# A change to a kernel

A Trainium2 kernel in raw Bass. Each change is traced through the code before it is run; then its result is given, and at the end why.

## The inputs

From the reference program:

~~~python
D_MODEL = 1024
BATCH = 1
SEQ = 256
DEPTH = 2
N_MIXERS = 2
D_FF = 4 * D_MODEL
RMS_EPS = 1e-6
NEG_INF = -1e30
GDN_HEADS = D_MODEL // 128
GDN_DK = 128
GDN_DV = 128
GDN_CONV = 5
GDN_CHUNK = 64
GDN_QKV = GDN_HEADS * (2 * GDN_DK + GDN_DV)
GDN_IN = GDN_QKV + GDN_HEADS * GDN_DV + 4 * GDN_HEADS
DSWA_CONFIGS = ((128, 1), (512, 4), (2048, 16))
DSWA_HEADS_PER_GROUP = 6
DSWA_HEAD_DIM = 64
DSWA_HEADS = len(DSWA_CONFIGS) * DSWA_HEADS_PER_GROUP
DSWA_WIDTH = DSWA_HEADS * DSWA_HEAD_DIM
REL_BUCKETS = 32
REL_MAX_DIST = 1024
N_LAYERS_A = (DEPTH + 1) // 2
N_LAYERS_B = DEPTH // 2
N_HEADS_MLA = 8
QK_NOPE = 64
QK_ROPE = 32
V_HEAD = 64
Q_RANK = 384
KV_RANK = 256
ROPE_THETA = 10000.0
Q_BLOCK = 128
MLA_WIDTH = N_HEADS_MLA * V_HEAD
POOL_WINDOWS = (2, 4, 8, 16)
POOL_GROUPS = 4
POOL_GROUP = 128
POOL_WIDTH = POOL_GROUPS * POOL_GROUP
POOL_OUT_GROUP = D_MODEL // POOL_GROUPS
CONV_HEADS = 8
CONV_HEAD_DIM = 64
CONV_WIDTH = CONV_HEADS * CONV_HEAD_DIM
CONV_K = 3
def setup_inputs(seed=0):
    out = dict(first_inputs(seed))
    for name, value in second_inputs(seed + 1).items():
        if name != "x":
            out[name + "_2"] = value
    return out
def setup_inputs(seed=0):
    import zlib
    import numpy as np
    out = dict(_drawn_inputs(seed))
    spreads = {}
    factors = {'rel_bias': 5.699,
     'gdn_norm_w': 3.651,
     'b_mod_2': 3.316,
     'b_gate_2': 8.0,
     'q_norm_g_2': 8.0,
     'w_uq_2': 2.718,
     'kv_norm_g_2': 8.0,
     'pool_scale_2': 5.067,
     'norm2_g_2': 3.663}
    for name, (base, spread) in spreads.items():
        noise = np.random.default_rng([zlib.crc32(name.encode()), seed]).standard_normal(out[name].shape)
        drawn = base * np.exp(spread * noise) if base else spread * noise
        out[name] = __import__('jax').numpy.asarray(drawn.astype(out[name].dtype))
    for name, factor in factors.items():
        out[name] = (out[name] * factor).astype(out[name].dtype)
    return out
~~~

## The kernel

This version passes the check below. Parts that the changes do not touch are left out, as marked.

~~~python
from contextlib import ExitStack
import math
import numpy as np
import concourse.bass as bass
from concourse import mybir
ALU = mybir.AluOpType
ACT = mybir.ActivationFunctionType
F32 = mybir.dt.float32
F32R = mybir.dt.float32r
I32 = mybir.dt.int32
U32 = mybir.dt.uint32
U8 = mybir.dt.uint8
AX = mybir.AxisListType.X
P = 128
D = 1024
KC = D // P
T = 256
TT = T // P
# ... lines 19 to 34 left out
NE, CAP, FF = 16, 32, 1024
# ... lines 36 to 57 left out
U_SEC = 79
# ... lines 59 to 61 left out
SEC_TURNS = SEC_UNITS // RING
(V_CQ, V_KV, V_PU, V_CX, V_CC, V_CB, V_UQ, V_UKV, V_OA, V_GL, V_OC, V_OUT, V_MOE) = (
    0, 1, 2, 3, 4, 5, 6, 7, 13, (8, 9, 11, 12, 14, 15), 10, 16, 18)
# ... lines 65 to 86 left out
def constants():
# ... lines 88 to 104 left out
    pm = np.zeros((4, T, T), np.float32)
    for g, w in enumerate((2, 4, 8, 16)):
        lo, hi = np.clip(t - w // 2, 0, T - 1), np.clip(t + w // 2 - 1, 0, T - 1)
        inside = (t[None] >= lo[:, None]) & (t[None] <= hi[:, None])
        pm[g] = inside / (hi - lo + 1).astype(np.float32)[:, None] - np.eye(T, dtype=np.float32)
    pool = pm.transpose(2, 0, 1).reshape(TT, P, 4, T).transpose(1, 0, 2, 3)
# ... lines 111 to 121 left out
def program(nc, A, out, stop=None):
    with ExitStack() as ctx:
        sb = lambda n, s, d=F32: ctx.enter_context(nc.sbuf_tensor(n, s, d))
        sems = {}
        def sem(n):
            if n not in sems:
                sems[n] = ctx.enter_context(nc.semaphore(n))
            return sems[n]
        PS = ctx.enter_context(nc.psum_tensor("psum", [P, 8, 512], F32))
        def both(name, shape):
            with nc.sbuf_tensor(name, shape, F32) as plain:
                pass
            return plain, sb(name + "_r", shape, F32R)
        slots = [both(f"ring{i}", [P, SLOT]) for i in range(RING)]
        ring, ring_r = [s[0] for s in slots], [s[1] for s in slots]
        X = sb("x_resid", [P, TT, D])
        XN, XN_R = both("x_normed", [P, TT, D])
        HT, HT_R = both("h_featmajor", [P, KC, T])
        base = sb("base", [P, 2 * P + 18])
        COLS = sb("param_cols", [P, 4 * P])
# ... lines 142 to 148 stand in the diff
        COS, SIN, ANG, KRD = (sb(n, [P, TT, 16])[:] for n in ("rotary_cos", "rotary_sin", "angles", "turns"))
        POSF = sb("pos_f", [P, TT])[:]
        marks = sb("block_masks", [P, NMASK], U8)
        rel_dram = nc.dram_tensor("rel_scratch", [NTRI, TT, 4, T], F32, kind="Internal").ap()
        ident, ones = base[:, 0:P], base[:, P:2 * P]
        freq, tokid = base[:, 2 * P:2 * P + 16], base[:, 2 * P + 16:2 * P + 18]
        class Carve:
            def __init__(self, at=0):
                self.at = at
            def __call__(self, *shape, parts=P):
                n = int(np.prod(shape))
                v = ar[0:parts, self.at:self.at + n]
# ... lines 161 to 232 left out
        WR = c(KC, NE)
# ... lines 234 to 255 left out
        MSM = c(MH, 2); MNM = c(MH, 2); SS2 = c(4); VAR2 = c(4); RS2 = c(4)
# ... lines 257 to 289 left out
        SCL = sb("norm_scale", [P, KC])[:]
        BIA = sb("norm_shift", [P, KC])[:]
# ... lines 292 to 310 left out
        def colof(name, i):
            return COLS[:, COL[name] + i:COL[name] + i + 1]
# ... lines 313 to 315 left out
        def _(sp):
# ... lines 317 to 322 left out
            def dump(n):
                sp.wait_ge(sem("x_ready"), n)
                sp.dma_start(out[0].rearrange("(t p) d -> p t d", p=P), X[:]).then_inc(sem("out_stored"), 16)
# ... lines 326 to 338 left out
            sp.dma_start(X[:], A["x"][0].rearrange("(t p) d -> p t d", p=P)).then_inc(sem("x_in"), 16)
# ... lines 340 to 376 left out
            sp.wait_ge(sem("x_ready"), 1)
# ... lines 378 to 388 left out
            sp.wait_ge(sem("x_ready"), 3)
# ... lines 390 to 394 left out
            with sp.Fori(0, NL) as L:
                tu = L * SEC_TURNS
# ... lines 397 to 402 left out
                sp.wait_ge(sem("x_ready"), L * 2 + 5)
                sp.dma_start(WPOOL, one(A["w_pool_2"]).rearrange("g c n -> c g n")).then_inc(sem("side_in"), 16)
                sp.dma_start(WR, pmajor(one(A["w_router_2"]))).then_inc(sem("side_in"), 16)
# ... lines 406 to 415 left out
                for u in range(2):
                    ld(V_OUT + u, halves(one(A["w_out_2"]), u))
                with sp.Fori(0, NE) as e:
                    two = lambda ap: one(ap)[bass.ds(e, 1)][0]
                    for m, name in enumerate(("w_gate_2", "w_up_2")):
                        for u in range(2):
                            load(U_SEC + V_MOE + 2 * m + u, pmajor(two(A[name]))[:, 4 * u:4 * u + 4, :], tu + e)
                    for u in range(2):
                        load(U_SEC + V_MOE + 4 + u, two(A["w_down_2"])[u * 512:(u + 1) * 512, :].rearrange("(j p r) n -> p j (r n)", p=P, r=2), tu + e)
            sp.wait_ge(sem("x_ready"), 9)
            sp.dma_start(FGR2, A["final_g_2"].rearrange("(a d) -> a d", a=1).partition_broadcast(P)[:, 0]).then_inc(sem("fgr_in"), 16)
            for t in range(TT):
                sp.wait_ge(sem("x_ready"), t + 1 + 9)
                sp.dma_start(out[0, t * P:(t + 1) * P, :], X[:, t, :]).then_inc(sem("out_stored"), 16)
            sp.wait_ge(sem("out_stored"), 16 * TT)
        def spent(eng, n, turns=0):
            eng.wait_ge(w_free[n % RING], turns + (n // RING + 1))
        def W(n, b, parts=P):
            a = SLOT // b
            return ring[n % RING][0:parts, 0:a * b].rearrange("p (a b) -> p a b", b=b)
# ... lines 436 to 440 left out
        def qkv_piece(eng, ch):
            if ch % 4 == 3:
                spent(eng, U_QKV + ch // 4)
# ... lines 444 to 446 left out
        def _(pe):
            mm = nc.tensor.matmul
            def by_rows(t):
                return XN[:, t, :].rearrange("p (q k) -> p k q", k=KC)
            def used(ins, n):
                ins.then_inc(w_free[n % RING], 1)
            def norm(k, pm=False):
                pe.wait_ge(sem("xn0"), k + 1)
                for t in range(TT):
                    if t == 1:
                        pe.wait_ge(sem("xn1"), k + 1)
                    for dc in range(KC):
                        o = pair(4 + dc // 2, P)[:, (dc % 2) * 2 + t]
                        ins = nc.tensor.transpose(o, by_rows(t)[:, dc] if pm else XN[:, t, dc * P:(dc + 1) * P], ident)
# ... lines 461 to 471 stand in the diff
                    spent(pe, MOD_UNITS[g])
                if m >= 1:
                    pe.wait_ge(sem("mod_out"), m)
                for k in range(KC):
                    ins = nc.tensor.transpose(pair(b + k // 4, P)[:, k % 4], MA[m % 2].rearrange("p (q k) -> p k q", k=KC)[:, k], ident)
                ins.then_inc(sem("mod_mm"), 1)
            pe.wait_ge(sem("params_in"), 16 + 16 * sum(len(g) for g in ROWS))
            for n, group in enumerate(ROWS):
                cnt = sum(x for _, x in group)
                ins = nc.tensor.transpose(PS[:, 3, n * P:n * P + cnt], XN[0:cnt, 1, n * P:(n + 1) * P], ident[0:cnt, 0:cnt])
            ins.then_inc(sem("cols_psum"), 1)
            norm(0)
            normed(0)
            def qkv(ch):
# ... lines 486 to 490 left out
                for k in range(KC):
                    ins = mm(bank(ch % 4, T), W(n, 512)[:, k, (ch % 4) * P:(ch % 4 + 1) * P], HT[:, k, :],
# ... lines 493 to 497 left out
            def turn(ch):
# ... lines 499 to 505 left out
                for t in range(TT):
                    ins = nc.tensor.transpose(PS[:, 4 + ch % 2, t * P:(t + 1) * P], src[:, t * P:(t + 1) * P], ident)
# ... lines 508 to 514 left out
            def gate_step(it, k):
# ... lines 516 to 518 left out
                ins = mm(bank(3), HT[:, k, t * P:(t + 1) * P], W(U_Z + u, 512)[:, k, :],
# ... lines 520 to 549 left out
            for it in range(4):
# ... lines 551 to 636 left out
                if it == 3:
                    for t in range(TT):
                        pe.wait_ge(sem("y_ready"), t + 1)
                        for dc in range(4):
                            ins = nc.tensor.transpose(pair(4 + t, P)[:, dc], YA[:, t, dc * P:(dc + 1) * P], ident)
# ... lines 642 to 658 left out
            for b in range(4):
# ... lines 660 to 664 left out
                for kk in range(4):
                    ins = mm(bank(b), Z[:, t, kk * P:(kk + 1) * P], W(U_GOUT, D)[:, kk, h * 512:(h + 1) * 512],
                             start=kk == 0, stop=False, skip_group_check=True)
            used(ins, U_GOUT)
            for t in range(TT):
                pe.wait_ge(sem("y_ready"), 2 + t + 1)
                for dc in range(4):
                    ins = nc.tensor.transpose(pair(4 + t, P)[:, dc], YB[:, t, dc * P:(dc + 1) * P], ident)
            ins.then_inc(sem("y_turned"), 1)
            pe.wait_ge(sem("y_back"), 4)
            def rows_product(n, turns, lhs, first, last):
                full(pe, n, turns)
                cnt = lhs.shape[1]
                order = [(kk, b) for b in range(4) for kk in range(cnt)]
                for kk, b in order:
# ... lines 680 to 686 stand in the diff
            if stop == "gdn":
                return
            def mlp(l, k_norm):
                def parts(i, hf):
# ... lines 691 to 697 left out
                def up(u, t, b):
# ... lines 699 to 702 left out
                    for hf in range(2):
                        wh, wl = parts(i, hf)
                        for kk in range(4):
                            k = 4 * hf + kk
                            if u == 0:
                                pe.wait_ge(sem("ht_ready"), 24 * l + 8 + 8 * t + k + 1)
                            c = slice(kk * 512, (kk + 1) * 512)
# ... lines 710 to 716 left out
                def down(u, first, last, m=None):
                    i = down_unit(u)
                    if last:
                        halves_ = [parts(i, 0), parts(i, 1)]
                        order = [(b, k) for b in range(4) for k in range(4)]
                    else:
                        halves_ = [parts(i, 0), None]
                        order = [(b, k) for k in range(4) for b in range(4)]
                    for b, k in order:
                        t, h = b // 2, b % 2
                        if halves_[k // 2] is None:
                            halves_[1] = parts(i, 1)
                        wh, wl = halves_[k // 2]
# ... lines 730 to 736 stand in the diff
                        if (b, k) == (3, 1) and m is not None:
                            mod_cols(m)
                    used(ins, mlp_unit(l, i))
                def turn(u):
# ... lines 741 to 743 left out
                    for t in range(TT):
                        for cc in range(4):
                            ins = nc.tensor.transpose(pair(6 + cc // 2, P)[:, (cc % 2) * 2 + t], RL[u % 2][:, t, cc * P:(cc + 1) * P], ident)
                    ins.then_inc(sem("rl_turned"), 1)
                norm_split(k_norm, 0)
                up(0, 0, 0)
                up(1, 0, 1)
                norm_split(k_norm, 1)
# ... lines 752 to 770 left out
            norm(2)
            normed(3)
# ... lines 773 to 775 left out
            def chunk(n):
# ... lines 777 to 781 left out
                for k in range(KC):
                    ins = mm(bank(n % 4, T), W(u, SCOLS)[:, k, (n % 3) * P:(n % 3 + 1) * P], HT[:, k, :],
# ... lines 784 to 788 left out
            def values(g, t):
# ... lines 790 to 796 left out
                for k in range(KC):
                    ins = mm(bank(t, SCOLS), HT[:, k, :].rearrange("p (m s) -> p s m", s=2)[:, t], W(n, SCOLS)[:, k, :],
# ... lines 799 to 819 left out
            def turn_p(j):
                pe.wait_ge(sem("s_scaled"), j + 1)
                for t in range(TT):
                    for n in range(4):
                        o = PS[:, 6, n * T + t * P:n * T + (t + 1) * P] if n < 2 else PS[:, 7, (n - 2) * T + t * P:(n - 2) * T + (t + 1) * P]
                        ins = nc.tensor.transpose(o, SP_[:, j % 2, t, n * P:(n + 1) * P], ident)
# ... lines 826 to 845 left out
            def out_steps(i, a, z):
# ... lines 847 to 849 left out
                    pe.wait_ge(sem("s_o_out"), 2 * i + 2)
                order = [(b, kk) for kk in range(3) for b in range(4)] if i < 2 else [(b, kk) for b in range(4) for kk in range(3)]
                for b, kk in order[a:z]:
# ... lines 853 to 859 stand in the diff
            pe.wait_ge(sem("rel_vec"), 1)
            for n in range(18):
                chunk(n)
# ... lines 863 to 903 left out
            if stop == "b1":
                return
            with pe.Fori(0, NL) as L:
# ... lines 907 to 913 stand in the diff
                        for k in range(KC):
                            ins = mm(bank(b + t, w), HT[:, k, t * P:(t + 1) * P], W(u2 + n, w)[:, k, :],
                                     start=k == 0, stop=k == KC - 1)
                        if t == 0:
                            ins.then_inc(sem("tok_mm"), 1)
                    used(ins, u2 + n)
                def feat(n, b):
                    full(pe, u2 + n, tu)
                    for ch in range(4):
                        for k in range(KC):
                            ins = mm(pair(b + ch // 2, T)[:, ch % 2], W(u2 + n, 512)[:, k, ch * P:(ch + 1) * P], HT[:, k, :],
                                     start=k == 0, stop=k == KC - 1, skip_group_check=True)
                    used(ins, u2 + n)
# ... lines 927 to 937 left out
                for cc in range(5):
                    for t in range(TT):
                        ins = nc.tensor.transpose(pair(4 + cc // 2, P)[:, (cc % 2) * 2 + t], CQ[:, t, cc * P:(cc + 1) * P], ident)
# ... lines 941 to 952 left out
                full(pe, u2 + V_UQ, tu)
                for t in range(TT):
                    for h in range(2):
                        for k in range(3):
                            ins = mm(bank(4 + 2 * t + h, 384), CQT[:, k, t * P:(t + 1) * P], W(u2 + V_UQ, 768)[:, k, h * 384:(h + 1) * 384],
                                     start=k == 0, stop=k == 2)
                used(ins, u2 + V_UQ)
                full(pe, u2 + V_UKV, tu)
                pe.wait_ge(sem("conv_y"), L + 1)
                for t in range(TT):
                    for h in range(2):
                        for k in range(2):
                            ins = mm(bank(2 * t + h), CQT[:, 3 + k, t * P:(t + 1) * P], W(u2 + V_UKV, D)[:, k, h * 512:(h + 1) * 512],
                                     start=k == 0, stop=k == 1)
                used(ins, u2 + V_UKV)
# ... lines 968 to 981 left out
                def gate(s):
# ... lines 983 to 991 left out
                    else:
                        wu = u2 + (V_OA if b == 0 else V_OC)
                        if dc == 0:
                            full(pe, wu, tu)
# ... lines 996 to 1012 left out
                for h in range(MH + 2):
# ... lines 1014 to 1020 left out
                    if 1 <= h <= MH:
# ... lines 1022 to 1025 left out
                        for t in range(TT):
                            for kt in range(TT):
                                ins = nc.tensor.transpose(pair(2 + g % 2, T)[:, kt, t * P:(t + 1) * P],
                                                          (MP, MP2)[g % 2][:, t, kt * P:(kt + 1) * P], ident)
# ... lines 1030 to 1043 left out
                for s in range(16, 24):
                    gate(s)
                def spread(ins_col, b, name):
                    for dc in range(KC):
# ... lines 1048 to 1064 stand in the diff
                ins.then_inc(sem("aff_turned"), 1)
                spread(8, 2, "g2")
                pe.wait_ge(sem("filled"), 1)
# ... lines 1068 to 1070 left out
                for j in range(2):
                    pe.wait_ge(sem("bd_ready"), L * 2 + j + 1)
                    mm(bank(6 + j), ones[0:NE, :], BD[0:NE, j, :], start=True, stop=True).then_inc(sem("picks_mm"), 1)
# ... lines 1074 to 1082 left out
                with pe.Fori(0, NE) as e:
                    te = tu + e
                    v = u2 + V_MOE
                    ev = L * NE + e
                    pe.wait_ge(sem("xge_ready"), ev + 1)
                    pe.wait_ge(sem("ys_out"), ev * 2 + 1)
                    for m in range(2):
                        if m == 1:
                            pe.wait_ge(sem("he_ready"), ev + 1)
                        for u in range(2):
                            full(pe, v + 2 * m + u, te)
                            for kk in range(4):
                                for j in range(4):
                                    ins = mm(PS[32 * j:32 * j + 32, 4 + m, 0:T], XGE[:, 4 * u + kk, :],
                                             W(v + 2 * m + u, D)[:, kk, j * T:(j + 1) * T],
                                             start=u == 0 and kk == 0, stop=u == 1 and kk == 3, tile_position=(0, 32 * j),
# ... lines 1099 to 1101 left out
                    for t in range(TT):
                        ins = nc.tensor.transpose(PS[:, 6, T + t * P:T + (t + 1) * P], SREP[:, t].rearrange("p a b -> p (a b)"), ident)
# ... lines 1104 to 1106 left out
                    for cc in range(2):
                        ins = nc.tensor.transpose(PS[:, 6, cc * P:(cc + 1) * P], HE.rearrange("p (q r) -> p r q", r=2)[:, cc], ident)
# ... lines 1109 to 1127 left out
        def _(dve):
            v = nc.vector
            settle = v.drain
            def bc(ap, n):
# ... lines 1132 to 1147 stand in the diff
                    src = pair(4 + dc // 2, T)[:, dc % 2]
                    if shift is None:
                        ins = v.tensor_scalar(HT[:, dc, :], src, scale(dc), None, ALU.mult)
                    else:
                        ins = v.tensor_scalar(HT[:, dc, :], src, scale(dc), shift(dc), ALU.mult, ALU.add)
                    ins.then_inc(sem("ht_ready"), 1)
            def split_rest(s, t, scale):
                for dc in range(KC):
# ... lines 1156 to 1158 left out
                    v.scalar_tensor_tensor(HT_R[:, dc, ts], PS[:, 4 + 2 * t + dc // 4, (dc % 4) * P:(dc % 4 + 1) * P], scale(dc),
                                           HTH_R[:, dc, ts].bitcast(F32), ALU.mult, ALU.subtract).then_inc(sem("ht_ready"), 1)
            def norm_split(r, s, scale):
                mean_square(r, lambda: split_rest(s, 0, scale))
# ... lines 1163 to 1177 stand in the diff
                    dve.wait_ge(sem("hi"), 32 * l + h + 1)
                    v.tensor_tensor(ring_r[slot][:, at], ring[slot][:, at], WH[h % 4].bitcast(F32),
                                    ALU.subtract).then_inc(sem("w_lo"), 1)
            def mod_unit(g):
# ... lines 1182 to 1186 left out
                for k in range(KC):
# ... lines 1188 to 1190 left out
                    else:
                        settle()
                        ins = v.scalar_tensor_tensor(acc, w, CACT[:, k:k + 1], acc, ALU.mult, ALU.add)
                ins.then_inc(w_free[n % RING], 1)
            def mod_sum(m, b=6):
                dve.wait_ge(sem("mod_mm"), m + 1)
                for i in range(2):
                    v.tensor_reduce(MSUM[:, 4 * i:4 * i + 4], pair(b + i, P), AX, ALU.add)
                settle()
                v.tensor_tensor(MODC[:].rearrange("p l c -> p (l c)")[:, 8 * m:8 * m + 8], MSUM,
                                PMC[:, PM_AT["b_mod_2"] + 8 * m:PM_AT["b_mod_2"] + 8 * m + 8], ALU.add).then_inc(sem("mod_out"), 1)
# ... lines 1202 to 1208 stand in the diff
                if ch >= 3:
                    dve.wait_ge(sem("silu"), ch - 2)
                if ch - 3 >= 16:
                    dve.wait_ge(sem("turned"), ch - 2)
                x, y = CP[:, ch % 3, :], CV[:, ch % 3, :]
                tap = lambda k: colof("gdn_conv_w", 24 * k + ch)
                v.tensor_scalar(y, x[:, 0:T], tap(0), None, ALU.mult)
                for k in range(1, 5):
                    settle()
                    ins = v.scalar_tensor_tensor(y, x[:, k:k + T], tap(k), y, ALU.mult, ALU.add)
# ... lines 1219 to 1241 left out
            v.tensor_scalar(KRD, ANG, 1.0 / TWO_PI, BIG, ALU.mult, ALU.add)
# ... lines 1243 to 1245 left out
            for cst in (c1, c2_, c3):
                v.scalar_tensor_tensor(ANG, KRD, -cst, ANG, ALU.mult, ALU.add)
                settle()
            v.tensor_scalar(COS, ANG, math.pi / 2, None, ALU.add)
# ... lines 1250 to 1252 left out
            v.scalar_tensor_tensor(COS, KRD, -TWO_PI, COS, ALU.mult, ALU.add)
# ... lines 1254 to 1257 left out
            spent(dve, U_AB)
            ab = PS[:, 6, 0:64].rearrange("p (t c) -> p t c", c=32)
            s2 = [SPT[:, i, :].rearrange("p (t c) -> p t c", c=16) for i in range(6)]
            v.tensor_tensor(s2[0], ab[:, :, 0:16], bm(DTB, 2), ALU.add)
# ... lines 1262 to 1264 left out
            v.tensor_scalar(RQK, RQK, 1e-6, None, ALU.add).then_inc(sem("gdn_ms"), 1)
# ... lines 1266 to 1285 left out
            def norm_sums(u, scratch):
# ... lines 1287 to 1296 left out
                v.tensor_scalar(so[:, :, hs4], so[:, :, hs4], 1.0 / P, EPS, ALU.mult, ALU.add).then_inc(sem("gdn_ms"), 1)
# ... lines 1298 to 1312 left out
            for it in range(4):
# ... lines 1314 to 1400 left out
                if d == 0:
                    v.tensor_tensor(o, pair(7, P), qs, ALU.add).then_inc(sem("core_done"), 1)
                else:
                    v.tensor_tensor(qs, pair(7, P), qs, ALU.add)
                    settle()
                    v.tensor_tensor(o, o, qs, ALU.add).then_inc(sem("core_done"), 1)
# ... lines 1407 to 1410 left out
            v.tensor_copy(HT[:, 4:8, P:T], pair(5, P)).then_inc(sem("y_back"), 1)
# ... lines 1412 to 1443 left out
            v.tensor_tensor(RV[0:SH, 512:NREL], PS[0:SH, 7, 0:T], RMK[0:SH, 512:NREL], ALU.add).then_inc(sem("rel_vec"), 1)
# ... lines 1445 to 1505 left out
            residual(3, lambda: spent(dve, dswa_unit(11)))
            settle()
            norm_split(3, 1, lambda dc: colof("norm_mlp", 8 + dc))
            mlp(1)
            settle()
            mean_square(4)
            dve.wait_ge(sem("fgr_in"), 16)
            for t in range(TT):
                v.scalar_tensor_tensor(X[:, t, :], X[:, t, :], rstd[:, t:t + 1], FGR, ALU.mult, ALU.mult).then_inc(
                    sem(("x_half", "x_ready")[t]), 1)
# ... lines 1516 to 1519 left out
            def rotate(x1, x2, t, shape):
# ... lines 1521 to 1527 left out
                v.tensor_tensor(r[3], x2, cs, ALU.mult)
                settle()
                v.tensor_tensor(x1, r[0], r[1], ALU.subtract)
# ... lines 1531 to 1537 stand in the diff
                    xs = X[:, t, h * 512:(h + 1) * 512]
                    v.tensor_tensor(TMP, bank(b), GR[:, h * 512:(h + 1) * 512], ALU.mult)
                    settle()
# ... lines 1541 to 1550 stand in the diff
                u2 = U_SEC
                mc = lambda k: MODC[:].rearrange("p l c -> p (l c)")[:, bass.ds(L * 48 + k * 8, 8)]
                pc = lambda name, w: COLS[:, bass.ds(L * w + COL[name], w)]
                def columns():
                    v.scalar_tensor_tensor(SCL, mc(1), 1.0, PMC[:, bass.ds(L * 8 + PM_AT["norm1_g_2"], 8)], ALU.add, ALU.mult)
                    v.tensor_copy(BIA, mc(0))
# ... lines 1557 to 1560 left out
                    v.tensor_copy(CW, pc("conv_w_2", 12))
                    v.tensor_copy(QKG[:, 0:3], pc("q_norm_g_2", 3))
                    v.tensor_copy(QKG[:, 3:5], pc("kv_norm_g_2", 2))
# ... lines 1564 to 1570 stand in the diff
                    else:
                        spent(dve, u2 + V_CQ, tu)
                    v.tensor_copy(CQ[:, t, 0:QR], bank(t, QR)).then_inc(sem("cq_out"), 1)
                for t in range(TT):
                    if t == 0:
                        dve.wait_ge(sem("tok_mm"), L * 3 + 5 + 2)
                    else:
                        spent(dve, u2 + V_KV, tu)
# ... lines 1579 to 1582 left out
                v.tensor_scalar(VAR2[:, 0:2], SS2[:, 0:2], 1.0 / QR, EPS, ALU.mult, ALU.add)
                v.tensor_scalar(VAR2[:, 2:4], SS2[:, 2:4], 1.0 / KVR, EPS, ALU.mult, ALU.add).then_inc(sem("var2"), 1)
# ... lines 1585 to 1593 left out
                spent(dve, u2 + V_CC, tu)
# ... lines 1595 to 1599 left out
                for k in (1, 2):
                    settle()
                    for ch in range(4):
                        v.scalar_tensor_tensor(BCT[:, ch, :], CZ[:, ch, k:k + T], CW[:, 4 * k + ch:4 * k + ch + 1], BCT[:, ch, :],
                                               ALU.mult, ALU.add)
                settle()
                spent(dve, u2 + V_CB, tu)
# ... lines 1607 to 1610 left out
                v.tensor_tensor(HT_R[:], HT[:], XH_R.bitcast(F32), ALU.subtract).then_inc(sem("x_lo"), 1)
# ... lines 1612 to 1618 left out
                spent(dve, u2 + V_UKV, tu)
# ... lines 1620 to 1630 left out
                def merge(s):
# ... lines 1632 to 1636 left out
                    else:
                        v.tensor_tensor(MTMP, y, sg, ALU.mult)
                        settle()
                        v.tensor_tensor(mg, mg, MTMP, ALU.add).then_inc(sem("merge"), 1)
# ... lines 1641 to 1657 left out
                        if h < MH - 1:
                            merge(2 * h + 1)
                dve.wait_ge(sem("m_pv"), L * 2 + 2)
# ... lines 1661 to 1672 stand in the diff
                v.tensor_reduce(RM, PS[:, 4, 0:TT * NE].rearrange("p (t e) -> p t e", e=NE), AX, ALU.max, negate=True).then_inc(sem("rm"), 1)
                dve.wait_ge(sem("aff_exp"), L + 1)
                v.reciprocal(RIN, RSM)
# ... lines 1676 to 1680 left out
                v.tensor_copy(AT[0:NE, :], PS[0:NE, 5, 0:T])
                cur, other = AT[0:NE, :], AT2[0:NE, :]
                for r in range(CAP // 8):
                    settle()
                    best = VALS[0:NE, 8 * r:8 * r + 8]
# ... lines 1686 to 1692 left out
                v.tensor_copy(IDXF[0:NE, :], IDXU[:])
                settle()
                eye16 = ident[0:NE, 0:NE].unsqueeze(2).to_broadcast([NE, NE, CAP])
                for j, src in enumerate((IDXF, VALS)):
                    v.tensor_tensor(BD[0:NE, j, :].rearrange("p (e s) -> p e s", s=CAP), bm(src[0:NE, :], NE), eye16,
# ... lines 1698 to 1706 left out
                for dc in range(1, KC, 2):
                    dve.wait_ge(sem("xg_mm"), L * 8 + dc + 1)
                    v.tensor_scalar(XG[:, dc, :], bank(4 + dc % 3), SCL[:, dc:dc + 1], BIA[:, dc:dc + 1],
                                    ALU.mult, ALU.add).then_inc(sem("xg_out1"), 1)
                settle()
                with dve.Fori(0, NE) as e:
                    te = tu + e
                    w = u2 + V_MOE
                    ev = L * NE + e
# ... lines 1716 to 1723 left out
                    spent(dve, w + 3, te)
                    v.tensor_tensor(HE, bank(5, T), SILG, ALU.mult).then_inc(sem("he_ready"), 1)
                    dve.wait_ge(sem("expert_done"), ev + 1)
                    for u in range(2):
                        if u == 0:
                            dve.wait_ge(sem("y_half"), ev + 1)
                        else:
# ... lines 1731 to 1738 stand in the diff
        @block.scalar
        def _(act):
            a = nc.scalar
            settle = a.drain
            def mean_square(r, x_count):
                if x_count is not None:
                    act.wait_ge(sem("x_half"), x_count)
                a.activation(XN[:, 0, :], X[:, 0, :], ACT.Square, accum_out=ssq[:, 0:1])
                settle()
                a.activation(var[:, 0:1], ssq[:, 0:1], ACT.Identity, scale=1.0 / D, bias=eps[:]).then_inc(sem("var0"), 1)
            def norm_split(r, s, x_count, scale):
                mean_square(r, x_count)
                act.wait_ge(sem("rstd_ready"), r * 2 + 1)
                a.activation(XN[:, 0, :], X[:, 0, :], ACT.Copy, scale=rstd[:, 0:1]).then_inc(sem("xn0"), 1)
                for t in range(TT):
                    act.wait_ge(sem("ht_psum"), 3 * s + t + 2)
                    for dc in range(KC):
                        a.activation(HTH_R[:, dc, t * P:(t + 1) * P], PS[:, 4 + 2 * t + dc // 4, (dc % 4) * P:(dc % 4 + 1) * P],
                                     ACT.Copy, scale=scale(dc)).then_inc(sem("h_hi"), 1)
            def norm(r, j, x_count, scale, shift=None):
                mean_square(r, x_count)
                act.wait_ge(sem("rstd_ready"), r * 2 + 1)
                a.activation(XN[:, 0, :], X[:, 0, :], ACT.Copy, scale=rstd[:, 0:1]).then_inc(sem("xn0"), 1)
                act.wait_ge(sem("ht_psum"), j + 1)
                for dc in range(4):
                    src = pair(4 + dc // 2, T)[:, dc % 2]
                    a.activation(HT[:, dc, :], src, ACT.Identity, scale=scale(dc),
                                 bias=0.0 if shift is None else shift(dc)).then_inc(sem("ht_ready"), 1)
            def high(l, i):
                full(act, mlp_unit(l, i))
                for hf in range(2):
# ... lines 1770 to 1772 left out
                    if i >= 2 and hf == 1:
                        spent(act, mlp_unit(l, i - 2))
                    a.copy(WH[h % 4], ring[mlp_unit(l, i) % RING][:, hf * HALF:(hf + 1) * HALF]).then_inc(sem("hi"), 1)
            act.wait_ge(sem("cols_psum"), 1)
            for n, group in enumerate(ROWS):
                cnt = sum(x for _, x in group)
                a.copy(COLS[:, n * P:n * P + cnt], PS[:, 3, n * P:n * P + cnt]).then_inc(sem("cols_ready"), 1)
# ... lines 1780 to 1783 left out
            norm(0, 0, None, lambda dc: colof("norm_mix", dc))
# ... lines 1785 to 1817 left out
            a.activation(s2[3], s2[2], ACT.Ln, bias=1.0).then_inc(sem("decay_out"), 1)
# ... lines 1819 to 1874 left out
            a.copy(HT[:, 4:8, 0:P], pair(4, P)).then_inc(sem("y_back"), 1)
# ... lines 1876 to 1924 left out
            def chunk(n):
# ... lines 1926 to 1931 left out
                if n < 9:
                    back = bass.AP(src.tensor, src.offset + T - 2, [list(src.ap[0]), [1, TT], [-2, P]])
                    ins = a.activation(dst, back, ACT.Copy, scale=SE ** -0.5)
# ... lines 1935 to 1937 left out
            def exps(j):
# ... lines 1939 to 1941 left out
                for t in range(TT):
                    p = SP_[:, j % 2, t, :]
                    a.activation(p, p, ACT.Exp, bias=NMX[:, j % 2, t:t + 1], accum_out=SM[:, j % 2, t:t + 1]).then_inc(sem("exp_done"), 1)
# ... lines 1945 to 1979 left out
            norm_split(3, 1, 3, lambda dc: colof("norm_mlp", 8 + dc))
            mlp(1)
            mean_square(4, 4)
            if stop == "b1":
                return
# ... lines 1985 to 1993 stand in the diff
                    if s % 4 == 0:
                        full(act, u2 + V_GL[s // 4], tu)
                    a.copy(WQ[s % 3], gate_weight(s)).then_inc(sem("hi"), 1)
                for i, (b, w) in enumerate(((0, QR), (2, KVR))):
                    for t in range(TT):
                        act.wait_ge(sem("cq_out"), L * 4 + 2 * i + t + 1)
                        a.activation(TMP[:, 0:w], CQ[:, t, b * (QR // 2):b * (QR // 2) + w], ACT.Square, accum_out=SS2[:, 2 * i + t:2 * i + t + 1])
                        settle()
                a.copy(ajunk[:], SS2[:, 3:4]).then_inc(sem("sq2"), 1)
                for t in range(TT):
                    if t == 0:
                        act.wait_ge(sem("tok_mm"), L * 3 + 5 + 3)
                    else:
                        spent(act, u2 + V_PU, tu)
                    ins = a.copy(PU[:, t, :], bank(4 + t))
                ins.then_inc(sem("pu_out"), 1)
                spent(act, u2 + V_CX, tu)
# ... lines 2011 to 2014 left out
                for cc in range(5):
                    a.activation(CQT[:, cc, :], pair(4 + cc // 2, T)[:, cc % 2], ACT.Copy, scale=QKG[:, cc:cc + 1]).then_inc(sem("cqt_out"), 1)
# ... lines 2017 to 2019 left out
                spent(act, u2 + V_UQ, tu)
                for b in range(4):
                    t, h = b // 2, b % 2
                    ins = a.activation(MQ[:, t, 4 * h:4 * h + 4, :].rearrange("p a b -> p (a b)"), bank(4 + b, 384), ACT.Copy, scale=DQK ** -0.5)
# ... lines 2024 to 2036 left out
                def sigmoid(s):
                    if s % 4 == 3:
                        spent(act, u2 + V_GL[s // 4], tu)
# ... lines 2040 to 2044 left out
                    a.activation(SG[:, s % 2, :], pair(6 + s % 2, T)[:, 0], ACT.Sigmoid, bias=BG[:, q:q + 1]).then_inc(sem("gate_out"), 1)
                    if s + 3 < 24:
                        gate_high(s + 3)
                for h in range(MH + 1):
                    if h < MH:
# ... lines 2050 to 2052 left out
                        for t in range(TT):
                            a.activation((MP, MP2)[h % 2][:, t, :], pair(h % 2, T)[:, t], ACT.Exp, bias=MNM[:, h, t:t + 1],
                                         accum_out=MSM[:, h, t:t + 1]).then_inc(sem("exp_done"), 1)
# ... lines 2056 to 2061 left out
                        sigmoid(2 * h + 1)
                act.wait_ge(sem("m_pv"), L * 2 + 1)
                a.copy(OT[:, 0:2, :], pair(4, T)).then_inc(sem("ot_out"), 1)
                for s in range(15, 24):
# ... lines 2066 to 2072 stand in the diff
                    a.activation(AFF[:, t, :], PS[:, 4, t * NE:(t + 1) * NE], ACT.Exp, bias=RM[:, t:t + 1], accum_out=RSM[:, t:t + 1])
                    settle()
                a.copy(ajunk[:], RSM[:, 1:2]).then_inc(sem("aff_exp"), 1)
                act.wait_ge(sem("spread"), L * 2 + 2)
                a.copy(GR.rearrange("p (q k) -> p k q", k=KC), PS[:, 2:4, :].rearrange("p a (k q) -> p (a k) q", q=P)).then_inc(sem("gr_out"), 1)
                for dc in range(0, KC, 2):
                    act.wait_ge(sem("xg_mm"), L * 8 + dc + 1)
                    a.activation(XG[:, dc, :], bank(4 + dc % 3), ACT.Identity, scale=SCL[:, dc:dc + 1], bias=BIA[:, dc:dc + 1]).then_inc(sem("xg_out0"), 1)
                with act.Fori(0, NE) as e:
                    te = tu + e
                    w = u2 + V_MOE
                    ev = L * NE + e
                    spent(act, w + 1, te)
# ... lines 2086 to 2092 left out
            mean_square(9, 9)
        @block.gpsimd
        def _(pool):
# ... lines 2096 to 2106 left out
            def norm(r):
                for t in range(TT):
                    pool.wait_ge(sem(f"var{t}"), r + 1)
                    rsqrt(rstd[:, t:t + 1], var[:, t:t + 1], 1).then_inc(sem("rstd_ready"), 1)
            norm(0)
# ... lines 2112 to 2158 left out
~~~

## The check

Each version is built for the chip and then run in the instruction-level simulator with its race detector on. The run must end, and the outputs must be finite and agree with the reference within bounds. A version can fail by a data race, a semaphore race, a deadlock, NaN or inf, wrong values, a read of memory that it has not written, or a refusal by the build. The simulator fills memory that was never written with NaN and refuses most reads of bytes that still belong to an earlier tile. The race detector takes semaphore waits and drains, with what follows from them, as order. Queue order serves between TensorE's matmuls and transposes, except in the row-tile case below; on another engine it does not order a compute instruction's write after an earlier compute instruction's read, whatever the distance. It also counts as data races, when nothing orders them, two engines on one PSUM bank and 32-partition quadrant, reads included; two matmuls from different row tiles of one tiling mode into one bank and quadrant; and two Pool instructions in which different Q7 cores both read or both write the same 16 partitions, the cores being counted from each operand's start partition. A wait on an engine's compute instruction covers its earlier compute instructions. Most reads of SBUF or PSUM bytes last written under another tensor's name are refused, padding included.

## Change 1, to the kernel above

~~~diff
--- before.py
+++ after.py
@@ -142,7 +142,7 @@
         PMC = sb("pmajor_cols", [P, 128])
         MODC = sb("mod_cols", [P, NL, 48])
         CACT = sb("c_act", [P, KC])
-        ssq = sb("ssq", [P, 2]); var = sb("var", [P, 2]); rstd = sb("rstd", [P, 2])
+        ssq = sb("ssq", [P, 2]); ssq_parts = sb("ssq_parts", [P, 2]); var = sb("var", [P, 2]); rstd = sb("rstd", [P, 2])
         nhalf = sb("neg_half", [P, 64])
         ar, ar_r = both("arena", [P, 20480])
         MSUM = sb("mod_sums", [P, 8])[:]
@@ -461,11 +461,11 @@
                 ins.then_inc(sem("ht_psum"), 1)
             def normed(k):
                 pe.wait_ge(sem("ht_ready"), k * 8 + 8)
-            def norm_split(k, t):
+            def norm_split(k, t, pm=False):
                 pe.wait_ge(sem(f"xn{t}"), k + 1)
                 for dc in range(KC):
                     ins = nc.tensor.transpose(PS[:, 4 + 2 * t + dc // 4, (dc % 4) * P:(dc % 4 + 1) * P],
-                                              XN[:, t, dc * P:(dc + 1) * P], ident)
+                                              by_rows(t)[:, dc] if pm else XN[:, t, dc * P:(dc + 1) * P], ident)
                 ins.then_inc(sem("ht_psum"), 1)
             def mod_cols(m, b=6):
                 for g in (2 * m, 2 * m + 1):
@@ -680,7 +680,7 @@
                     t, h = b // 2, b % 2
                     ins = mm(bank(b), lhs[:, kk, t * P:(t + 1) * P], W(n, D)[:, kk, h * 512:(h + 1) * 512],
                              start=first and kk == 0, stop=last and kk == cnt - 1, skip_group_check=True)
-                    if last and (kk, b) == (cnt - 1, 1):
+                    if last and kk == cnt - 1 and b in (1, 2):
                         ins.then_inc(sem("half_mm"), 1)
                 used(ins, n)
             rows_product(U_GOUT + 1, 0, HT[:, 4:8, :], False, True)
@@ -730,7 +730,7 @@
                         c = slice((k % 2) * D + h * 512, (k % 2) * D + (h + 1) * 512)
                         ts = slice(t * P, (t + 1) * P)
                         ins = three(bank(b), MTH_R[:, k, ts], MT_R[:, k, ts], wh[:, c], wl[:, c], first and k == 0, last and k == 3)
-                        if last and (b, k) == (1, 3):
+                        if last and k == 3 and b in (1, 2):
                             ins.then_inc(sem("half_mm"), 1)
                         if (b, k) == (3, 1):
                             ins.then_inc(sem("half_used"), 1)
@@ -853,7 +853,7 @@
                     t, h = b // 2, b % 2
                     ins = mm(bank(b), SOT[:, 3 * kk + i, t * P:(t + 1) * P], W(n, D)[:, kk, h * 512:(h + 1) * 512],
                              start=i == 0 and kk == 0, stop=i == 2 and kk == 2, skip_group_check=True)
-                    if i == 2 and (b, kk) == (1, 2):
+                    if i == 2 and kk == 2 and b in (1, 2):
                         ins.then_inc(sem("half_mm"), 1)
                 if z == 12:
                     used(ins, n)
@@ -907,7 +907,7 @@
                 tu = L * SEC_TURNS
                 u2 = U_SEC
                 norm(L * 2 + 4, True)
-                normed(L * 2 + 6)
+                pe.wait_ge(sem("ht_ready"), L * 24 + 48 + 8)
                 def tok(n, w, b):
                     full(pe, u2 + n, tu)
                     for t in range(TT):
@@ -1048,17 +1048,22 @@
                         ins = mm(pair(b + dc // 4, P)[:, dc % 4], GCOL[:, ins_col + dc:ins_col + dc + 1].to_broadcast([P, P]), ident,
                                  start=True, stop=True, skip_group_check=True)
                     ins.then_inc(sem("spread"), 1)
+                def router(t):
+                    for k in range(KC):
+                        ins = mm(PS[:, 4, t * NE:(t + 1) * NE], HT[:, k, t * P:(t + 1) * P], WR[:, k, :], start=k == 0, stop=k == KC - 1)
+                    return ins
                 pe.wait_ge(sem("gcol"), L + 1)
                 spread(0, 4, "g1")
                 pe.wait_ge(sem("merge"), L * 24 + 24)
                 for u in range(2):
                     rows_product(u2 + V_OUT + u, tu, MG[:, 4 * u:4 * u + 4, :], u == 0, u == 1)
-                norm(L * 2 + 5, True)
-                normed(L * 2 + 7)
-                for t in range(TT):
-                    for k in range(KC):
-                        ins = mm(PS[:, 4, t * NE:(t + 1) * NE], HT[:, k, t * P:(t + 1) * P], WR[:, k, :], start=k == 0, stop=k == KC - 1)
-                ins.then_inc(sem("router_mm"), 1)
+                for t in range(TT):
+                    norm_split(L * 2 + 5, t, True)
+                    if t == 1:
+                        pe.wait_ge(sem("ht_ready"), L * 24 + 48 + 16)
+                        router(0)
+                pe.wait_ge(sem("ht_ready"), L * 24 + 48 + 24)
+                router(1).then_inc(sem("router_mm"), 1)
                 pe.wait_ge(sem("aff_ready"), L + 1)
                 for t in range(TT):
                     ins = nc.tensor.transpose(PS[0:NE, 5, t * P:(t + 1) * P], AFF[:, t, :], ident)
@@ -1132,16 +1137,24 @@
                 return ap.unsqueeze(2).to_broadcast([ap.shape[0], ap.shape[1], n])
             def bm(ap, n):
                 return ap.unsqueeze(1).to_broadcast([ap.shape[0], n, ap.shape[1]])
-            def mean_square(r, meanwhile=None):
-                v.tensor_tensor_reduce(out=XN[:, 1, :], in0=X[:, 1, :], in1=X[:, 1, :], scale=1.0, scalar=0.0,
-                                       op0=ALU.mult, op1=ALU.add, accum_out=ssq[:, 1:2])
+            def square_part(h):
+                xs = X[:, 1, h * 512:(h + 1) * 512]
+                v.tensor_tensor_reduce(out=XN[:, 1, h * 512:(h + 1) * 512], in0=xs, in1=xs, scale=1.0, scalar=0.0,
+                                       op0=ALU.mult, op1=ALU.add, accum_out=ssq_parts[:, h:h + 1])
+            def mean_square(r, meanwhile=None, parts=True):
+                if parts:
+                    settle()
+                    v.tensor_tensor(ssq[:, 1:2], ssq_parts[:, 0:1], ssq_parts[:, 1:2], ALU.add)
+                else:
+                    v.tensor_tensor_reduce(out=XN[:, 1, :], in0=X[:, 1, :], in1=X[:, 1, :], scale=1.0, scalar=0.0,
+                                           op0=ALU.mult, op1=ALU.add, accum_out=ssq[:, 1:2])
                 settle()
                 v.tensor_scalar(var[:, 1:2], ssq[:, 1:2], 1.0 / D, EPS, ALU.mult, ALU.add).then_inc(sem("var1"), 1)
                 if meanwhile:
                     meanwhile()
                 dve.wait_ge(sem("rstd_ready"), r * 2 + 2)
-            def norm(r, j, scale, shift=None, meanwhile=None):
-                mean_square(r, meanwhile)
+            def norm(r, j, scale, shift=None, meanwhile=None, parts=True):
+                mean_square(r, meanwhile, parts)
                 v.tensor_scalar(XN[:, 1, :], X[:, 1, :], rstd[:, 1:2], None, ALU.mult).then_inc(sem("xn1"), 1)
                 dve.wait_ge(sem("ht_psum"), j + 1)
                 for dc in range(4, KC):
@@ -1163,15 +1176,22 @@
                 v.tensor_scalar(XN[:, 1, :], X[:, 1, :], rstd[:, 1:2], None, ALU.mult).then_inc(sem("xn1"), 1)
                 split_rest(s, 1, scale)
             def residual(n, complete):
-                dve.wait_ge(sem("half_mm"), n)
+                dve.wait_ge(sem("half_mm"), 2 * n - 1)
                 for b in range(4):
                     t, h = b // 2, b % 2
                     if b == 2:
-                        ins.then_inc(sem("x_half"), 1)
+                        dve.wait_ge(sem("half_mm"), 2 * n)
+                    elif b == 3:
                         complete()
                     xs = X[:, t, h * 512:(h + 1) * 512]
                     ins = v.tensor_tensor(xs, bank(b), xs, ALU.add)
-                ins.then_inc(sem("x_ready"), 1)
+                    if b == 1:
+                        ins.then_inc(sem("x_half"), 1)
+                    elif b == 3:
+                        ins.then_inc(sem("x_ready"), 1)
+                    if b >= 2:
+                        settle()
+                        square_part(h)
             def low(l, i):
                 for hf in range(2):
                     h, slot, at = 2 * i + hf, mlp_unit(l, i) % RING, slice(hf * HALF, (hf + 1) * HALF)
@@ -1202,7 +1222,7 @@
             dve.wait_ge(sem("x_in"), 16)
             dve.wait_ge(sem("cols_psum"), 1)
             dve.wait_ge(sem("cols_ready"), 4)
-            norm(0, 0, lambda dc: colof("norm_mix", dc))
+            norm(0, 0, lambda dc: colof("norm_mix", dc), parts=False)
             dve.wait_ge(sem("filled"), 1)
             def conv(ch):
                 dve.wait_ge(sem("chunk_out"), ch + 1)
@@ -1531,7 +1551,7 @@
                 ins = v.tensor_tensor(x2, r[2], r[3], ALU.add)
                 settle()
                 return ins
-            def gated_residual(n, tile1_ready):
+            def gated_residual(n, tile1_first, tile1_ready, parts):
                 dve.wait_ge(sem("gr_out"), n)
                 for b in range(4):
                     t, h = b // 2, b % 2
@@ -1541,10 +1561,15 @@
                     ins = v.tensor_tensor(xs, xs, TMP, ALU.add)
                     if b == 1:
                         ins.then_inc(sem("x_half"), 1)
+                    elif b == 3:
+                        ins.then_inc(sem("x_ready"), 1)
+                    settle()
+                    if b >= 2 and parts:
+                        square_part(h)
+                    if b == 1:
+                        tile1_first()
+                    elif b == 2:
                         tile1_ready()
-                    elif b < 3:
-                        settle()
-                ins.then_inc(sem("x_ready"), 1)
                 settle()
             with dve.Fori(0, NL) as L:
                 tu = L * SEC_TURNS
@@ -1564,7 +1589,7 @@
                     settle()
                     v.memset(CZ[:, :, 0:1], 0.0)
                     v.memset(CZ[:, :, 257:258], 0.0).then_inc(sem("gcol"), 1)
-                norm(L * 2 + 5, L * 2 + 6, lambda dc: SCL[:, dc:dc + 1], lambda dc: BIA[:, dc:dc + 1], meanwhile=columns)
+                norm(L * 2 + 5, L * 3 + 6, lambda dc: SCL[:, dc:dc + 1], lambda dc: BIA[:, dc:dc + 1], meanwhile=columns, parts=False)
                 for t in range(TT):
                     if t == 0:
                         dve.wait_ge(sem("tok_mm"), L * 3 + 5 + 1)
@@ -1661,12 +1686,16 @@
                 v.tensor_copy(OT[:, 2:4, :], pair(5, T)).then_inc(sem("ot_out"), 1)
                 for s in range(15, 24):
                     merge(s)
-                dve.wait_ge(sem("half_mm"), L + 5)
-                gated_residual(L * 2 + 1, lambda: (settle(), spent(dve, u2 + V_OUT + 1, tu)))
                 v.scalar_tensor_tensor(SCL, mc(4), 1.0, PMC[:, bass.ds(L * 8 + PM_AT["norm2_g_2"], 8)], ALU.add, ALU.mult)
                 v.tensor_copy(BIA, mc(3))
-                settle()
-                norm(L * 2 + 6, L * 2 + 7, lambda dc: SCL[:, dc:dc + 1], lambda dc: BIA[:, dc:dc + 1])
+                dve.wait_ge(sem("half_mm"), L * 2 + 9)
+                gated_residual(L * 2 + 1, lambda: dve.wait_ge(sem("half_mm"), L * 2 + 10), lambda: spent(dve, u2 + V_OUT + 1, tu), True)
+                mean_square(L * 2 + 6)
+                v.tensor_scalar(XN[:, 1, :], X[:, 1, :], rstd[:, 1:2], None, ALU.mult).then_inc(sem("xn1"), 1)
+                dve.wait_ge(sem("ht_psum"), L * 3 + 9)
+                for dc in range(4, KC):
+                    v.tensor_scalar(HT[:, dc, P:T], PS[:, 7, (dc % 4) * P:(dc % 4 + 1) * P], SCL[:, dc:dc + 1], BIA[:, dc:dc + 1],
+                                    ALU.mult, ALU.add).then_inc(sem("ht_ready"), 1)
                 dve.wait_ge(sem("xn_hi"), L + 1)
                 v.tensor_tensor(XN_R[:], XN[:], XNH_R.bitcast(F32), ALU.subtract)
                 dve.wait_ge(sem("router_mm"), L + 1)
@@ -1731,8 +1760,8 @@
                             spent(dve, w + 5, te)
                         v.tensor_copy(YS[:, u, :], bank((7, 4)[u])).then_inc(sem("ys_out"), 1)
                 dve.wait_ge(sem("expert_done"), L * NE + NE + 1)
-                gated_residual(L * 2 + 2, settle)
-            mean_square(9)
+                gated_residual(L * 2 + 2, settle, settle, False)
+            mean_square(9, parts=False)
             dve.wait_ge(sem("fgr_in"), 32)
             for t in range(TT):
                 v.scalar_tensor_tensor(X[:, t, :], X[:, t, :], rstd[:, t:t + 1], FGR2, ALU.mult, ALU.mult).then_inc(sem("x_ready"), 1)
@@ -1985,9 +2014,9 @@
             with act.Fori(0, NL) as L:
                 tu = L * SEC_TURNS
                 u2 = U_SEC
-                norm(L * 2 + 5, L * 2 + 6, L * 2 + 5, lambda dc: SCL[:, dc:dc + 1], lambda dc: BIA[:, dc:dc + 1])
+                norm(L * 2 + 5, L * 3 + 6, L * 2 + 5, lambda dc: SCL[:, dc:dc + 1], lambda dc: BIA[:, dc:dc + 1])
                 for dc in range(0, KC, 4):
-                    act.wait_ge(sem("ht_ready"), L * 16 + 48 + 8)
+                    act.wait_ge(sem("ht_ready"), L * 24 + 48 + 8)
                     ins = a.copy(XH_R[:, dc:dc + 4, :], HT[:, dc:dc + 4, :])
                 ins.then_inc(sem("x_hi"), 1)
                 def gate_high(s):
@@ -2066,7 +2095,14 @@
                     sigmoid(s)
                 act.wait_ge(sem("spread"), L * 2 + 1)
                 a.copy(GR.rearrange("p (q k) -> p k q", k=KC), PS[:, 4:6, :].rearrange("p a (k q) -> p (a k) q", q=P)).then_inc(sem("gr_out"), 1)
-                norm(L * 2 + 6, L * 2 + 7, L * 2 + 6, lambda dc: SCL[:, dc:dc + 1], lambda dc: BIA[:, dc:dc + 1])
+                mean_square(L * 2 + 6, L * 2 + 6)
+                act.wait_ge(sem("rstd_ready"), (L * 2 + 6) * 2 + 1)
+                a.activation(XN[:, 0, :], X[:, 0, :], ACT.Copy, scale=rstd[:, 0:1]).then_inc(sem("xn0"), 1)
+                for t in range(TT):
+                    act.wait_ge(sem("ht_psum"), L * 3 + 8 + t)
+                    for dc in range(KC - 4 * t):
+                        a.activation(HT[:, dc, t * P:(t + 1) * P], PS[:, 4 + 2 * t + dc // 4, (dc % 4) * P:(dc % 4 + 1) * P], ACT.Identity,
+                                     scale=SCL[:, dc:dc + 1], bias=BIA[:, dc:dc + 1]).then_inc(sem("ht_ready"), 1)
                 a.copy(XNH_R, XN[:]).then_inc(sem("xn_hi"), 1)
                 act.wait_ge(sem("rm"), L + 1)
                 for t in range(TT):
~~~

### Trace

1. The hunks, in order.
 - a: new SBUF `ssq_parts` [P,2].
 - b: PE `norm_split` gains `pm`.
 - c, d, e: `half_mm` is incremented twice per product (after b=1 and b=2), in `rows_product`, `down` and `out_steps`.
 - f: PE `normed(L*2+6)` becomes `ht_ready >= L*24+56`.
 - g: router split per tile, `norm_split(L*2+5, t, True)`, bank 4 columns 0..31.
 - h: DVE `square_part`, `mean_square(parts)`, `norm(parts)`.
 - i: `residual` waits 2n-1 and 2n, and calls `square_part`.
 - j: first norm `parts=False`.
 - k: `gated_residual` has new callbacks.
 - l: DVE loop norm uses `ht_psum` index L*3+6.
 - m: DVE second norm open-coded, `ht_psum >= L*3+9`, tile 1 dc 4..7.
 - n: last calls.
 - o: ACT index changes and open-coded second norm.

2. `half_mm` counts. Users before the loop: `residual` with n = 1 (gdn), 2 (mlp 0), 3 (attention), 4 (mlp 1), judged from the old loop wait `L+5`, which at L=0 was 5. Doubled: 8 before the loop, so V_OUT gives 9 and 10. DVE waits `L*2+9` and `L*2+10`. The counts match. In `rows_product` `last` is true only for U_GOUT+1 and V_OUT+1, and `cnt` is 4, so (3,1) and (3,2) fire once each. In `down`, `last` orders by b then k, so k==3 with b=1, then b=2. In `out_steps` with i==2 the order is also b-major. In `down` the same `ins` takes `half_mm` at (1,3) and (2,3), while `half_used` sits on (3,1), so no instruction carries two increments.

3. `residual(n)`. b=0 and b=1 run after 2n-1: banks 0 and 1 are done. b=2 after 2n: bank 2 is done. b=3 runs `complete()`, a `spent` on the unit's w_free, whose increment follows the last matmul. `x_half` sits on the b=1 add. Can PE write bank 3 while DVE reads bank 2? Different banks, so no collision.

4. `square_part(h)` in `residual`. After the b=2 add, `settle()` drains DVE, then X[:,1,0:512] is read, XN[:,1,0:512] is written and `ssq_parts[:,0:1]` accumulated. Who still reads XN tile 1 at that moment? The earlier version wrote XN[:,1,:] after bank 3 was complete. Earlier readers include PE transposes of the previous norm, which DVE's waits cover long before. For mlp, HT and XN were consumed before the last `down`; in the loop XN readers are treated in step 8. The b=3 square follows a drain as well. Then `mean_square` begins with `settle()`, adds the two parts into ssq[:,1:2], drains, and writes var. ACT writes only ssq[:,0:1]. The old var/rstd reuse order by the pool is unchanged.

5. Does the early square overwrite something living in XN? `ROWS` params lay in XN tile 1, consumed before `norm(0)`. Whether XN is used as scratch in the gdn or attention parts is in left-out lines. The old write to XN tile 1 came one half later on the same engine, and the only new order is that bank 3's matmuls may still run. Those read lhs such as `HT[:, 4:8]`, `MTH_R`, `SOT` and `MG`. HT is separate from XN. MTH_R and SOT are defined in left-out lines, so overlap with XN cannot be settled there; names SOT and MG look like arena carves.

6. `ht_psum` counts. Before the loop: `norm(0)` gives 1, `norm_split` two (2, 3), `norm(2)` 1 (4), `norm_split` two (5, 6). ACT used `3*s + t + 2`: s=0 gives 2 and 3, s=1 gives 5 and 6, which agrees. Loop, L=0: `norm` gives 7, then the split gives 8 and 9. DVE norm waits `j+1 = L*3+7`; ACT the same; ACT second waits `L*3+8+t` = 8, 9; DVE waits `L*3+9`. The period of 3 per layer agrees. NL is DEPTH-style; N_LAYERS_B is 1.

7. `ht_ready` counts. Before: 8 + 16·... : mlp wait is `24*l + 8 + 8*t + k + 1`, so norm 8, split 16, norm 8, split 16 = 48. Loop norm: 8 → 56, and PE and ACT wait `L*24+56`. The second norm: ACT t=0 gives 8 increments (dc 0..7), t=1 gives `KC-4` = 4; DVE gives 4. Total 16, thus 72 = `L*24+48+24`, matching the last wait. The middle wait is `L*24+48+16` = 64, meant for the eight ACT tile 0 increments. Can DVE's increments fill it instead? DVE waits for `ht_psum >= 9`, which PE posts in `norm_split(..., 1)`. PE issues `norm_split(t=1)` before waiting for 64. So after `ht_psum` 9, DVE may post 4 increments while ACT has posted only 4 of tile 0. The sum reaches 64 with HT[:,4:8,0:P] unwritten by ACT.

8. Is that possibility closed? PE order: `norm_split(5,0)` waits `xn0`, transposes, ht_psum 8. `norm_split(5,1)` waits `xn1`, transposes, ht_psum 9. Then `pe.wait_ge(ht_ready, 64)`, `router(0)`. ACT after ht_psum 8 runs eight activations of width 128. DVE after ht_psum 9 runs four tensor_scalars of width 128 on PS bank 7. No wait in the printed DVE lines holds these behind ACT's tile 0: before them come `mean_square`, `rstd_ready`, the XN scale with `xn1` and `ht_psum >= 9`. So the wait for 64 can be met by 8 from ACT, or by 4 from DVE with 4 from ACT, or other mixes.

9. Does the same sharing occur in passing code? The mlp `up` wait `24*l + 8 + 8*t + k + 1` has DVE alone as producer, in order. The first norm's wait for all 8 from ACT and DVE is a full total, which any order satisfies. The new 64 is a partial sum over two producers whose increments are mutually unordered: a wait that different increments can meet. `router(0)` then reads `HT[:, k, 0:P]` for k 0..7, which ACT's queue may not have written.

10. Does timing keep it hidden? A race detector that works from orderings reports regardless of actual timing. With real timing, tile 0 is ready early (`x_half` precedes tile 1's products), so ACT likely finishes first; the values would then be right, yet the order is unproved. The semaphore fault at the wait and the data race on HT are the same event seen twice.

11. PSUM in the split. Router tile 0 writes bank 4, columns 0..15. ACT's tile 0 reads banks 4 and 5 via `PS[:, 4+2*t+dc//4]`. Under ACT-only counting the wait would cover them; under mixed counting PE writes bank 4 while ACT may read it. ACT's t=1 dc 0..3 reads bank 6 and DVE reads bank 7: disjoint from bank 4. `router(1)` follows the full total. Transposes into banks 4 and 5 come after GR's `spread` copy: ACT issues that copy before `xn0` on the same queue, and PE waits on `xn0`, covering it.

12. `gated_residual` and the rest. After b=1: `tile1_first` waits 10 before bank 2 is read; after b=2, `spent` before bank 3. `settle()` follows each add, so `square_part` reads settled X. SCL and BIA are written earlier by DVE; ACT reads them after `rstd_ready`/`x_half`, posted later by DVE after drains, and merges do not read SCL. ACT's previous SCL readers are the loop norm, which PE's waits and `merge` long follow. The `parts=False` paths at `mean_square(9)` and both first norms recompute the full square.

13. Weighing: counts for `half_mm`, `ht_psum` and the totals of `ht_ready` close. The intermediate threshold `L*24+48+16` does not: ACT and DVE both feed it without order. The forecast is a semaphore race at that wait, with the HT and bank 4 data race as its consequence and the next likeliest report.

Verdict before the run: it fails with a semaphore race (chance of passing: 12 in 100).

### Result

The version failed with a semaphore race.

~~~text
SemaphoreRace: DVE (I-8744) increments semaphore 124:ht_ready from 64 to 65 and is not ordered after PE (I-6224)'s wait for it >= 64, which can be met by Activation (I-10223) (incremented it to 57), Activation (I-10224) (incremented it to 58), Activation (I-10225) (incremented it to 59), Activation (I-10226) (incremented it to 60), Activation (I-10227) (incremented it to 61), Activation (I-10228) (incremented it to 62), Activation (I-10229) (incremented it to 63), Activation (I-10230) (incremented it to 64) and also by Activation (I-10223) (incremented it to 57), Activation (I-10224) (incremented it to 58), Activation (I-10225) (incremented it to 59), Activation (I-10226) (incremented it to 60), Activation (I-10227) (incremented it to 61), Activation (I-10228) (incremented it to 62), Activation (I-10229) (incremented it to 63) and this update: on hardware the wait may pass after either.
~~~

## Trying a fix

Steps 7 and 8 found it: PE (I-6224) waits for `ht_ready` >= 64 and counts Activation I-10223 to I-10230, yet DVE (I-8744) can replace I-10230. DVE's four increments must follow those eight; a DVE wait before them supplies that and keeps the router split.

~~~diff
--- before.py
+++ after.py
@@ -1694,4 +1694,5 @@
                 v.tensor_scalar(XN[:, 1, :], X[:, 1, :], rstd[:, 1:2], None, ALU.mult).then_inc(sem("xn1"), 1)
                 dve.wait_ge(sem("ht_psum"), L * 3 + 9)
+                dve.wait_ge(sem("ht_ready"), L * 24 + 48 + 16)
                 for dc in range(4, KC):
                     v.tensor_scalar(HT[:, dc, P:T], PS[:, 7, (dc % 4) * P:(dc % 4 + 1) * P], SCL[:, dc:dc + 1], BIA[:, dc:dc + 1],
~~~

DVE can no longer post before Activation's eight tile 0 increments, so both waits for 64 have one set of producers. Activation's tile 1 increments follow in its own queue, and the last total stays 72. Activation's tile 0 needs only `ht_psum` 8, so no cycle arises. What remains is an early `square_part` write to `XN` against a reader in left-out lines, or another hidden fault. Chance of passing: 85 in 100.

The patched version passed the check.

The run passed, so the check now accepts the order at the wait for 64, and no fault hidden behind the race showed. The patched version was not run on a chip. The patch cures the fault with more order than the data needs: DVE's tile 1 writes no longer overlap Activation's tile 0 writes. A separate tile 0 semaphore would keep that overlap. The forecast's worry about an `XN` reader in left-out lines was a guess.

## Why change 1 failed

The rule, from the message: a wait must not be one that different increments can meet. An uncounted increment is safe when ordered after the wait, or after the increments that the wait counted. Before the change `normed(L * 2 + 7)` asked for 64 as the full total of a norm with eight increments, so their order did not matter.

A chip could be harmed: with four to seven ACT writes done the wait may pass, and `router(0)` then reads old `HT[:, k, 0:P]` for some k in 4 to 7. The Trainium skill's overview calls unsynchronised concurrent access a real hazard. Whether the timing would hit it is not run.

The trace in hindsight. The forecast of a semaphore race at that wait was right, and steps 7 and 8 decided it.

Step 11, "PE writes bank 4 while ACT may read it", is false: DVE posts at most 4, so reaching 64 takes at least 4 from ACT, and those are dc 0 to 3, all of bank 4. ACT can be left reading bank 5 or 6, not bank 4. Step 13's "HT and bank 4 data race" is false for bank 4 for the same reason. The `HT` race follows from the code, though no run reported it; the patched version orders it.

Step 12, "`rstd_ready`/`x_half`, posted later by DVE", is false for `rstd_ready`: Pool's `rsqrt` line posts it.

Step 4 says that the loop's XN readers "are treated in step 8"; that is false, since step 8 treats only how `ht_ready` can reach 64. Step 5 rested on left-out lines. Step 10's timing was a guess.

To carry over. When one tile's part of a wait is split off from a shared total, check that every increment that the partial wait does not count is ordered after that wait or after the increments that it counts. If a second engine feeds the same semaphore with neither order, its increments can stand in for some of the first engine's, and the threshold no longer proves that all of the first engine's writes are done.
